# Modulated transformer block with bidirectional state-space mixing, Fourier mixing and expert routing

A Trainium2 kernel in Tile, and a series of changes to it. Each change is traced through the code, then its result is given.

The kernel normalises and modulates 512 tokens and a 256-token context, splits each operand into a high and a low part, and accumulates the first projection in eight waves over the 1024-deep contraction. In each wave after wave 0 `gemv` forms the modulation columns `modc`, `make_h` and `make_c` form the modulated inputs, and `mm3` adds three matmuls to each PSUM accumulator; a two-direction state-space scan, Fourier mixing, gates and routed experts follow. Working buffers are `S` tiles, one at a time per numbered tag, while PSUM is shared as five `mm` and three `sd` tiles, and a tile receives its slot at its first write. Read and write dependencies between engines are tracked automatically. `in_order` and `hold` add edges that keep chosen stretches of the compute engines' streams in program order.

## The inputs

The reference program's inputs, by name, type and shape:

~~~text
x: float32 [1, 512, 1024]
c: float32 [1, 1024]
ctx: float32 [1, 256, 1024]
c_ctx: float32 [1024]
w_mod: float32 [1, 1024, 6144]
b_mod: float32 [1, 6144]
norm_mix_pre: float32 [1, 1024]
norm_mix_post: float32 [1, 1024]
norm_ffn_pre: float32 [1, 1024]
norm_ffn_post: float32 [1, 1024]
w_in: float32 [1, 1024, 6704]
conv_w: float32 [1, 3, 2560]
conv_b: float32 [1, 2560]
dt_bias: float32 [1, 2, 24]
a_log: float32 [1, 2, 24]
d_skip: float32 [1, 24]
ssd_norm: float32 [1, 1536]
w_fourier: float32 [1, 512, 1024]
w_ssd_out: float32 [1, 1536, 1024]
b_gate: float32 [1, 2, 1024]
w_out: float32 [1, 1024, 1024]
w_router: float32 [1, 1024, 16]
w_e_gate: float32 [1, 16, 1024, 1024]
w_e_up: float32 [1, 16, 1024, 1024]
w_e_down: float32 [1, 16, 1024, 1024]
~~~

## The kernel

This version passes the check below. Parts that the changes do not touch are left out, as marked.

~~~python
from contextlib import ExitStack
import numpy as np
import concourse.bass as bass
import concourse.tile as tile
from concourse import mybir
from concourse._compat import with_exitstack
F32 = mybir.dt.float32
F32R = mybir.dt.float32r
BF16 = mybir.dt.bfloat16
I32 = mybir.dt.int32
AF = mybir.ActivationFunctionType
ALU = mybir.AluOpType
AX = mybir.AxisListType
P = 128
T = 512
TC = 256
D = 1024
KT = 8
G = 4
HG = 6
NH = 24
NCH = 4
NE = 16
CAP = 64
EPS = 1e-6
NEG = -1e30
_COLS = {}
def _col_layout():
    off = 0
    for name, n in (("gain1", 8), ("bsh1", 8), ("bsc1", 8), ("bmod2", 32), ("post1", 8), ("pre2", 8),
                    ("post2", 8), ("cw0", 20), ("cw1", 20), ("cw2", 20), ("cb", 20), ("ssdn", 12),
                    ("bgate", 16), ("dskip", 12), ("cc", 16)):
        _COLS[name] = (off, n)
        off += n
    return off
_NCOL = _col_layout()
WARM = 36
CUTS = ((0, 1024, 2048), (0, 1024, 2048), (0, 1024, 2048), (0, 512, 1024, 1536, 2048))
WARM0 = (22, 2, 4)
PAT = ["sfsfsfsfsfsfsfss"] * 4
ND = 4 * 258 + 2 * P + 257
def _ap(ap, offset, dims):
    return bass.AP(tensor=ap.tensor, offset=ap.offset + offset, ap=dims)
@with_exitstack
def block_kernel(ctx: ExitStack, tc: tile.TileContext, a: dict, out: bass.AP):
    nc = tc.nc
    sync, act, dve, pool, pe = nc.sync, nc.scalar, nc.vector, nc.gpsimd, nc.tensor
    engines = {e.engine for e in (act, dve, pool, pe)}
    cp = ctx.enter_context(tc.tile_pool(name="const", bufs=1))
    sp = ctx.enter_context(tc.tile_pool(name="slab", bufs=1))
    tp = ctx.enter_context(tc.tile_pool(name="tmp", bufs=2))
    dp = ctx.enter_context(tc.tile_pool(name="dscr", bufs=1, space=bass.MemoryType.DRAM))
    pm = ctx.enter_context(tc.tile_pool(name="pmm", bufs=5, space=bass.MemoryType.PSUM))
    ps = ctx.enter_context(tc.tile_pool(name="psd", bufs=3, space=bass.MemoryType.PSUM))
    def S(name, slot):
        return sp.tile([P, 2048], F32, name=name, tag=f"S{slot}")
    def MM(name):
        return pm.tile([P, 512], F32, name=name, tag="mm")
    def SD(name):
        return ps.tile([P, 512], F32, name=name, tag="sd")
    def R(ap):
        return ap.bitcast(F32R)
    def v(t, off, *dims):
        n = int(np.prod(dims))
        s = t[:, off:off + n]
        if len(dims) == 2:
            return s.rearrange("p (a b) -> p a b", b=dims[1])
        if len(dims) == 3:
            return s.rearrange("p (a b c) -> p a b c", b=dims[1], c=dims[2])
        return s
    def in_order(first, engines=engines):
        ins = nc.cur_bb.bb.instructions
        k = next(k for k in reversed(range(len(ins))) if ins[k] is first)
        last = {}
        for i in ins[k:]:
            if i.engine in engines:
                if i.engine in last:
                    tc.add_manual_dep(i, last[i.engine].name,
                                      mybir.DependencyInfo(mybir.DependencyClass.NoSync, mybir.DependencyReason.DATA),
                                      reason="order")
                last[i.engine] = i
    def hold_order(begin, engines_):
        last = {}
        for i in nc.cur_bb.bb.instructions[begin:]:
            if i.engine in engines_:
                if i.engine in last:
                    tc.add_manual_dep(i, last[i.engine].name,
                                      mybir.DependencyInfo(mybir.DependencyClass.NoSync, mybir.DependencyReason.DATA),
                                      reason="order")
                last[i.engine] = i
    def hold(begin, anchors):
        for i in nc.cur_bb.bb.instructions[begin:]:
            for a in anchors:
                if i.engine == a.engine:
                    tc.add_manual_dep(i, a.name, mybir.DependencyInfo(mybir.DependencyClass.NoSync, mybir.DependencyReason.DATA),
                                      reason="order")
    cols = cp.tile([P, _NCOL], F32, name="cols")
    def col(name, i=0, n=1):
        o, m = _COLS[name]
        return cols[:, o + i:o + i + n]
    xT = [S(f"xT{i}", i) for i in range(2)]
    act.dma_start(cols, a["cols"])
    for i in range(4):
        sync.dma_start(xT[i // 2][:, 1024 * (i % 2):1024 * (i % 2) + 1024], a["xT"][i // 2][:, 1024 * (i % 2):1024 * (i % 2) + 1024])
    misc = S("misc", 20)
    rowc = misc[:, 1952:2048]
    wmod = []
    wav = []
    def load_wave(j):
        w = S(f"wmod{j}", 5 + j % 3)
        sync.dma_start(w, a["wmod1"][j])
        wmod.append(w)
        w = S(f"wav{j}", 21 + j % 2)[:, 0:640]
        sync.dma_start(w, a["w_wave"][j])
        wav.append(w)
    load_wave(0)
    load_wave(1)
    cT = S("cT", 3)
    sync.dma_start(cT, a["ctxT"])
    sync.dma_start(rowc, a["rowc"])
    mats = cp.tile([P, 2 * P + 64], F32, name="mats")
    ones, ident = mats[:, 0:P], mats[:, P:2 * P]
    iota = mats[:, 2 * P:2 * P + 64]
    dts_ = S("dts", 19)
    U, L, SLs, SUs = [dts_[:, 1536 + P * i:1536 + P * i + P] for i in range(4)]
    pool.memset(ones, 1.0)
    for m, sgn, base, op in ((ident, 1, 0, ALU.is_equal), (U, 1, 0, ALU.is_ge), (L, -1, 0, ALU.is_ge),
                             (SLs, -1, -1, ALU.is_ge), (SUs, 1, -1, ALU.is_ge)):
        pool.affine_select(out=m, in_=ones, pattern=[[sgn, P]], compare_op=op, fill=0.0, base=base,
                           channel_multiplier=-sgn)
    pool.iota(iota, pattern=[[1, 64]], base=0, channel_multiplier=0, allow_small_or_imprecise_dtypes=True)
    Ub = cp.tile([P, P], BF16, name="Ub")
    onesb = cp.tile([P, P], BF16, name="onesb")
    zerob = cp.tile([P, P], BF16, name="zerob")
    pool.memset(zerob, 0.0)
    pool.tensor_copy(Ub, U)
    pool.tensor_copy(onesb, ones)
    sel = cp.tile([P, 2], F32, name="sel")
    dve.tensor_add(sel, ident[:, 0:2], ident[:, 32:34])
    dve.tensor_add(sel, sel, ident[:, 64:66])
    dve.tensor_add(sel, sel, ident[:, 96:98])
    act.activation(misc[:, 1280:1281], ones[:, 0:1], AF.Silu)
    cc = v(misc, 1024, 8, 32)
    pool.memset(cc, 0.0)
    act.activation(cc[:, :, 0:2], col("cc", 0, 16).rearrange("p (k e) -> p k e", e=2), AF.Silu)
    rs = S("rs", 18)
    rtok = cp.tile([P, 4, 6], F32, name="rtok")
    nhalf = cp.tile([P, 4], F32, name="nhalf")
    pool.memset(nhalf, -0.5)
    pss = MM("pss")
    prs = MM("prs")
    wc_ps = [SD(f"w0c_{i}") for i in range(2)]
    def rstd_tok(y, ssum, m, t, n):
        dve.tensor_scalar(m, ssum, 1.0 / n, EPS, op0=ALU.mult, op1=ALU.add)
        newton(y, m, t)
    def newton(y, m, t, between=()):
        pool.tensor_tensor(y, m, nhalf[:, 0:y.shape[-1]], op=ALU.pow)
        for f in between:
            f()
    def bcast_rows(dst, src, n):
        for c in range(n):
            pe.matmul(dst[:, 128 * c:128 * c + 128], lhsT=src[:, c:c + 1].to_broadcast([P, P]), rhs=ident,
                      start=True, stop=True)
    zero = rs[:, 1536:1792].bitcast(BF16)
    pool.memset(rs[:, 1536:1792], 0.0)
    def sum_squares(pss, src, slots, w):
        q = [S(f"sq{w}{i}", slots[i]) for i in range(len(src))]
        sq = [t[:, 1024 * k:1024 * k + 1024] for t in q for k in range(2)]
        n = len(sq) - 1
        for i, p in enumerate(sq):
            act.activation(p, src[i // 2][:, 1024 * (i % 2):1024 * (i % 2) + 1024], AF.Square)
            for h in range(512, w - 1, -256) if w == 256 else (512,):
                dve.tensor_add(p[:, 0:h], p[:, 0:h], p[:, h:2 * h])
            if 0 < i < n:
                dve.tensor_add(sq[0][:, 0:w], sq[0][:, 0:w], p[:, 0:w])
        for c in range(w // 128):
            for k in (0, n):
                pe.matmul(pss[:, c:c + 1], lhsT=sq[k][:, 128 * c:128 * c + 128], rhs=ones[:, 0:1], start=(k == 0), stop=(k == n))
    bsc1p = dts_[:, 1392:1400]
    dve.tensor_scalar_add(bsc1p, col("bsc1", 0, 8), 1.0)
    gps = SD("gps")
    modc = v(dts_, 1400, 8, 4)
    def gemv_rows(j):
        w = wmod[j]
        for r in range(2):
            for g in range(4):
                kt = 4 * r + g
                pe.matmul(gps[32 * g:32 * g + 32, 0:256], lhsT=cc[:, kt, :], rhs=w[:, 256 * kt:256 * kt + 256],
                          start=(r == 0), stop=(r == 1))
        gsb = tp.tile([P, 256], F32, name=f"gsb{j}", tag="xw")
        act.copy(gsb, gps[:, 0:256])
        return gsb
    def gemv_cols(j, gsb):
        for s in range(2):
            pe.matmul(gps[:, 256 + 4 * j + 2 * s:258 + 4 * j + 2 * s], lhsT=gsb[:, 128 * s:128 * s + 128], rhs=sel,
                      start=True, stop=True)
    def gemv_mod(j):
        dve.tensor_scalar_add(modc[:, j, 0:2], gps[:, 256 + 4 * j:258 + 4 * j], col("bsh1", j))
        dve.tensor_scalar(modc[:, j, 2:4], gps[:, 258 + 4 * j:260 + 4 * j], bsc1p[:, j:j + 1], col("gain1", j),
                          op0=ALU.add, op1=ALU.mult)
    def gemv(j):
        gemv_cols(j, gemv_rows(j))
        gemv_mod(j)
    rsb = rs[:, 0:768]
    wl_ps = [MM(f"w0_{i}") for i in range(5)]
    def warm(dst, n):
        for _ in range(n):
            pe.matmul(dst, lhsT=zerob, rhs=zerob[:, None, :].to_broadcast([P, 4, P]), start=True, stop=True)
    def split(hi, lo, src):
        act.copy(hi, src)
        dve.tensor_sub(lo, src, hi.bitcast(F32))
    wavs = {}
    def wave_weights(j):
        wavs[j] = S(f"wavs{j}", (8, 9, 17)[j % 3])
        split(R(wavs[j][:, 0:640]), R(wavs[j][:, 640:1280]), wav[j])
    warm(wl_ps[4], 1)
    first = nc.cur_bb.bb.instructions[-1]
    warm(wl_ps[4], WARM0[0])
    sum_squares(pss, xT, (2, 4), 512)
    gsb0 = gemv_rows(0)
    rstd_tok(rtok[:, 0, 0:4], pss[:, 0:4], rtok[:, 1, 0:4], rtok[:, 2, 0:4], D)
    wave_weights(0)
    warm(wl_ps[4], WARM0[1])
    bcast_rows(prs, rtok[:, 0, 0:4], 4)
    gemv_cols(0, gsb0)
    warm(wl_ps[4], WARM0[2])
    hhi = [S(f"hhi{i}", 10 + i) for i in range(2)]
    hlo = [S(f"hlo{i}", 12 + i) for i in range(2)]
    chi, clo = S("chi", 14), S("clo", 15)
    def HH(kt):
        return R(v(hhi[kt // 4], 512 * (kt % 4), 512))
    def HL(kt):
        return R(v(hlo[kt // 4], 512 * (kt % 4), 512))
    def CH(kt):
        return R(v(chi, 256 * kt, 256))
    def CL(kt):
        return R(v(clo, 256 * kt, 256))
    def make_h(j):
        xs = v(xT[j // 4], 512 * (j % 4), 512)
        dve.tensor_mul(xs, xs, rsb[:, 0:512])
        dve.tensor_scalar(xs, xs, modc[:, j, 2:3], modc[:, j, 0:1], op0=ALU.mult, op1=ALU.add)
        act.copy(HH(j), xs)
        dve.tensor_sub(HL(j), xs, HH(j).bitcast(F32))
    def first_h():
        xs = v(xT[0], 0, 512)
        dve.tensor_mul(xs, xs, prs)
        gemv_mod(0)
        act.activation(HH(0), xs, AF.Identity, bias=modc[:, 0, 0:1], scale=modc[:, 0, 2:3])
        dve.tensor_scalar(xs, xs, modc[:, 0, 2:3], modc[:, 0, 0:1], op0=ALU.mult, op1=ALU.add)
        act.copy(rsb[:, 0:512], prs)
        dve.tensor_sub(HL(0), xs, HH(0).bitcast(F32))
    def make_c(j):
        if j == 0:
            begin = len(nc.cur_bb.bb.instructions)
            sum_squares(wc_ps[0], [cT], (2,), 256)
            hold(begin, h0)
            rstd_tok(rtok[:, 0, 4:6], wc_ps[0][:, 0:2], rtok[:, 1, 4:6], rtok[:, 2, 4:6], D)
            bcast_rows(wc_ps[1], rtok[:, 0, 4:6], 2)
            act.copy(rsb[:, 512:768], wc_ps[1][:, 0:256])
            for i in range(2):
                pe.matmul(wc_ps[i], lhsT=zero[:, 0:128], rhs=zero, start=True, stop=False)
        cs = v(cT, 256 * j, 256)
        dve.tensor_mul(cs, cs, rsb[:, 512:768])
        dve.tensor_scalar(cs, cs, modc[:, j, 3:4], modc[:, j, 1:2], op0=ALU.mult, op1=ALU.add)
        act.copy(CH(j), cs)
        dve.tensor_sub(CL(j), cs, CH(j).bitcast(F32))
    def mm3(dst, wh, wl, kt, hi, lo, nk=KT, start=True, stop=True):
        pe.matmul(dst, lhsT=wh, rhs=hi, start=(kt == 0 and start), stop=False)
        pe.matmul(dst, lhsT=wh, rhs=lo, start=False, stop=False)
        pe.matmul(dst, lhsT=wl, rhs=hi, start=False, stop=(kt == nk - 1 and stop))
    def conv(psum, ct, dst, rows, width):
        with tc.high_priority():
            act.activation(dst, psum, AF.Identity, bias=col("cb", ct), scale=col("cw1", ct))
            d3 = dst.rearrange("p (r w) -> p r w", w=width)
            p3 = psum.rearrange("p (r w) -> p r w", w=width)
            dve.scalar_tensor_tensor(d3[:, :, 1:width], p3[:, :, 0:width - 1], col("cw0", ct), d3[:, :, 1:width],
                                     op0=ALU.mult, op1=ALU.add)
            dve.scalar_tensor_tensor(d3[:, :, 0:width - 1], p3[:, :, 1:width], col("cw2", ct), d3[:, :, 0:width - 1],
                                     op0=ALU.mult, op1=ALU.add)
            act.activation(dst, dst, AF.Silu)
    CT_OF = lambda g, i: g * 3 + i if i < 3 else (12 + g if i == 3 else 16 + g)
    raw = []
    def wtile(idx, slot=None):
        if not raw:
            raw.append(S("raw", 7))
        w = raw[0][:, 1024 * (idx % 2):1024 * (idx % 2) + 1024]
        sync.dma_start(w, a["w_rest"][idx])
        hl = S(f"whl{idx}", (9, 18)[idx % 2] if slot is None else slot)
        with tc.high_priority():
            split(R(hl[:, 0:1024]), R(hl[:, 1024:2048]), w)
        return R(hl[:, 0:1024]), R(hl[:, 1024:2048])
    def proj_tile(idx, lat, ctxp=None):
        whi, wlo = wtile(idx)
        for kt in range(KT):
            wh = whi[:, 128 * kt:128 * kt + 128]
            wl = wlo[:, 128 * kt:128 * kt + 128]
            mm3(lat, wh, wl, kt, HH(kt), HL(kt))
            if ctxp is not None:
                mm3(ctxp, wh, wl, kt, CH(kt), CL(kt))
    A = [S("A0", 16)]
    wc = [wc_ps[i // 2][:, 256 * (i % 2):256 * (i % 2) + 256] for i in range(4)]
    def wave_ctx(j):
        make_c(j)
        for i in range(4):
            wh, wl = R(wavs[j][:, 128 * i:128 + 128 * i]), R(wavs[j][:, 640 + 128 * i:768 + 128 * i])
            mm3(wc[i], wh, wl, j, CH(j), CL(j), start=False, stop=(i % 2 == 1))
    first_h()
    in_order(first)
    h0 = nc.cur_bb.bb.instructions[-2:]
    for j in range(KT):
        if j + 2 < KT:
            load_wave(j + 2)
        if j + 1 < KT:
            begin = len(nc.cur_bb.bb.instructions)
            gemv(j + 1)
            make_h(j + 1)
            wave_weights(j + 1)
            if j == 0:
                hold(begin, h0)
        w = wavs[j]
        if j == 0:
            for n, (l, x) in enumerate(((0, HH(0)), (640, HH(0)), (0, HL(0)))):
                for i in range(5):
                    pe.matmul(wl_ps[i], lhsT=R(w[:, l + 128 * i:l + 128 + 128 * i]), rhs=x, start=(n == 0), stop=False)
        else:
            for i in range(5):
                mm3(wl_ps[i], R(w[:, 128 * i:128 + 128 * i]), R(w[:, 640 + 128 * i:768 + 128 * i]), j, HH(j), HL(j))
        if j > 0:
            wave_ctx(j - 1)
    wave_ctx(KT - 1)
    B = [S("B0", 17)]
    def conv_group(g, i, lat, ctxp):
        dst = A[g][:, 512 * i:512 * i + 512] if i < 4 else B[g][:, 0:512]
        conv(lat, CT_OF(g, i), dst, 8, 64)
        for k in range(len(ctxp)):
            j = i + 1 - len(ctxp) + k
            conv(ctxp[k], CT_OF(g, j), B[g][:, 512 + 256 * j:768 + 256 * j], 1, 256)
    for i in range(5):
        conv_group(0, i, wl_ps[i], wc[i:i + 1])
    wdr, wdt = S("wdr", 5), S("wdt", 6)
    sync.dma_start(wdr[:, 0:384], a["w_dt"])
    wd3 = v(wdt, 0, KT, 96)
    split(R(wd3[:, :, 0:48]), R(wd3[:, :, 48:96]), v(wdr, 0, KT, 48))
    dtT = S("dtT", 4)
    pdt, pdc = MM("pdt"), MM("pdc")
    sel48 = dts_[0:96, 1432:1480]
    pool.tensor_add(sel48, ident[0:96, 0:48], ident[0:96, 48:96])
    for p, hi, lo, n in ((pdt, HH, HL, 512), (pdc, CH, CL, 256)):
        for kt in range(KT):
            for x in (hi, lo):
                pe.matmul(p[0:96, 0:n], lhsT=R(wd3[:, kt]), rhs=x(kt), start=(kt == 0 and x is hi),
                          stop=(kt == KT - 1 and x is lo))
    with tc.high_priority():
        act.copy(dtT[0:96, 0:512], pdt[0:96, :])
        act.copy(dtT[0:96, 512:768], pdc[0:96, 0:256])
        dtp = SD("dtp")
        for c in range(6):
            pe.matmul(dtp[:, 48 * c:48 * c + 48], lhsT=dtT[0:96, 128 * c:128 * c + 128], rhs=sel48, start=True, stop=True)
        dt, dta, q, pl = [dts_[:, 288 * i:288 * i + 288] for i in range(4)]
        acum, rowsb = dts_[:, 1152:1344], q[0:96, 0:256]
        w3 = lambda t: t.rearrange("p (c e) -> p c e", e=48)
        arow = dts_[:, 1344:1392]
        dve.tensor_tensor(w3(dt), dtp[:, 0:288].rearrange("p (c e) -> p c e", e=48),
                          rowc[:, None, 0:48].to_broadcast([P, 6, 48]), op=ALU.add)
        dve.scalar_tensor_tensor(dta, dt, -1.0, dt, op0=ALU.mult, op1=ALU.min)
        act.activation(dta, dta, AF.Exp)
        first = nc.cur_bb.bb.instructions[-1]
# ... lines 368 to 374 left out
        NT = 6
        dve.tensor_scalar(pl, q, 2.0 / (2 * NT + 1), None, op0=ALU.mult)
        for k in range(NT - 1, 0, -1):
            dve.scalar_tensor_tensor(pl, pl, 2.0 / (2 * k + 1), q, op0=ALU.add, op1=ALU.mult)
        dve.tensor_scalar_add(pl, pl, 2.0)
        dve.tensor_mul(pl, pl, dta)
        dve.scalar_tensor_tensor(dt, dt, 0.0, pl, op0=ALU.max, op1=ALU.add)
        dve.tensor_tensor(w3(dta), w3(dt), arow[:, None, :].to_broadcast([P, 6, 48]), op=ALU.mult)
        dts = w3(dt)
        csm = v(misc, 1472, 2, 4, 24)
# ... lines 385 to 390 left out
        pc4 = v(pc, 0, 4, 96)
        for k, (m, lo) in enumerate(((U, 0), (L, 24), (SLs, 0), (SUs, 24))):
            pe.matmul(pc[:, 96 * k:96 * k + 96], lhsT=m, rhs=dtl[:, :, lo:lo + 24], start=True, stop=True)
        act.copy(acum, pc[:, 0:192])
        wst = v(misc, 1280, 2, 4, 24)
        act.activation(wst.rearrange("p d c h -> p (d c h)"), pc[:, 192:384], AF.Exp)
        dve.tensor_tensor(wst, wst, dts[:, 0:4].rearrange("p c (d h) -> p d c h", d=2), op=ALU.mult)
        dve.tensor_sub(csf, csf, acum)
        pt = SD("pt")
# ... lines 400 to 403 left out
        c0, c1 = dta3[:, 4], dta3[:, 5]
        pe.matmul(pk[:, 0, 0:24], lhsT=SLs, rhs=c0[:, 0:24], start=True, stop=False)
        pe.matmul(pk[:, 0, 0:24], lhsT=ones, rhs=c1[:, 0:24], start=False, stop=True)
        pe.matmul(pk[:, 1, 0:24], lhsT=SLs, rhs=c1[:, 0:24], start=True, stop=True)
        pe.matmul(pk[:, 0, 24:48], lhsT=SUs, rhs=c0[:, 24:48], start=True, stop=True)
        pe.matmul(pk[:, 1, 24:48], lhsT=SUs, rhs=c1[:, 24:48], start=True, stop=False)
        pe.matmul(pk[:, 1, 24:48], lhsT=ones, rhs=c0[:, 24:48], start=False, stop=True)
        wcx = v(misc, 1856, 2, 48)
        act.activation(wcx, pk, AF.Exp)
        dve.tensor_mul(wcx, wcx, dts[:, 4:6])
        prow = SD("prow")
        for d in range(2):
            pe.transpose(prow[0:96, 128 * d:128 * d + 128], acum[:, 96 * d:96 * d + 96], ident)
        act.copy(rowsb, prow[0:96, 0:256])
        rowd = dp.tile([2, 96, 128], F32, name="rowd")
        sync.dma_start(rowd.rearrange("d c t -> c d t"), rowsb.rearrange("c (d t) -> c d t", d=2))
    def run(work):
        for _ in work:
            pass
    def ssd(g):
        X = A[g]
# ... lines 425 to 427 left out
        with tc.high_priority():
            for c in range(6):
                p = SD(f"ptr{g}_{c}")
                for i in range(4):
                    src = X[:, 512 * i + 128 * c:512 * i + 128 * c + 128] if c < 4 else \
                        B[g][:, 512 + 256 * i + 128 * (c - 4):512 + 256 * i + 128 * (c - 3)]
                    pe.transpose(p[:, 128 * i:128 * i + 128], src, ident)
                dst = xb[:, 512 * c:512 * c + 512] if c < 4 else Hs[c - 4][:, 1536:2048]
                act.copy(dst, p)
        tok = lambda c: xb[:, 512 * c:512 * c + 512] if c < 4 else Hs[c - 4][:, 1536:2048]
        H = lambda d, c: Hs[d][:, 384 * c:384 * c + 384]
        def weighted(w, c, name):
            t = tp.tile([P, 384], F32, name=name, tag="xw")
            dve.tensor_tensor(t.rearrange("p (h q) -> p h q", h=HG),
                              tok(c)[:, 0:384].rearrange("p (h q) -> p h q", h=HG),
                              w[:, :, None].to_broadcast([P, HG, 64]), op=ALU.mult)
            return t
        for d in range(2):
            p = SD(f"pcs{g}_{d}")
            for c in range(2):
                t = weighted(wcx[:, c, 24 * d + HG * g:24 * d + HG * g + HG], 4 + c, f"xwc{g}{d}{c}")
                pe.matmul(p[:, 0:384], lhsT=tok(4 + c)[:, 384:512], rhs=t, start=(c == 0), stop=(c == 1))
            act.copy(H(d, 0 if d == 0 else 3), p[:, 0:384])
        for k in range(3):
            for d in range(2):
                c, n = (k, k + 1) if d == 0 else (3 - k, 2 - k)
                t = weighted(wst[:, d, c, HG * g:HG * g + HG], c, f"xw{g}{d}{c}")
                p = SD(f"pst{g}_{d}{c}")
                pe.matmul(p[:, 0:384], lhsT=tok(c)[:, 384:512], rhs=t, start=True, stop=True)
                hn = H(d, n)
                dve.tensor_tensor(hn.rearrange("p (h q) -> p h q", h=HG), H(d, c).rearrange("p (h q) -> p h q", h=HG),
                                  cdec[:, c, 24 * d + HG * g:24 * d + HG * g + HG][:, :, None].to_broadcast([P, HG, 64]),
                                  op=ALU.mult)
                dve.tensor_add(hn, hn, p[:, 0:384])
        pcb = SD(f"pcb{g}")
# ... lines 463 to 465 left out
        cb = tp.tile([P, 512], F32, name=f"cb{g}", tag="cb")
        act.copy(cb, pcb)
        for i in range(3):
            act.activation(X[:, 512 * i:512 * i + 512], X[:, 512 * i:512 * i + 512], AF.Copy,
                           scale=col("dskip", 3 * g + i))
        def decays(c):
            for b in range(2):
                hs = HG * g + 3 * b
                rm = S(f"rm{g}{c}{b}", (21, 22, 23, 8)[2 * (c % 2) + b])
                rb, mk = v(rm, 0, 2, 3, 128), v(rm, 768, 2, 3, 128)
                sync.dma_start(rb, _ap(rowd, (24 * c + hs) * 128, [[0, P], [96 * 128, 2], [1, 3 * 128]]))
                pool.affine_select(out=mk[:, 0], in_=rb[:, 0], pattern=[[0, 3], [1, 128]], compare_op=ALU.is_ge,
                                   fill=NEG, base=0, channel_multiplier=-1)
                pool.affine_select(out=mk[:, 1], in_=rb[:, 1], pattern=[[0, 3], [-1, 128]], compare_op=ALU.is_ge,
                                   fill=NEG, base=0, channel_multiplier=1)
                dve.tensor_tensor(mk, mk, csm[:, :, c, hs:hs + 3][:, :, :, None].to_broadcast([P, 2, 3, 128]), op=ALU.add)
                mf = mk.rearrange("p d h t -> p (d h t)")
                act.activation(mf, mf, AF.Exp)
                rf = rb.rearrange("p d h t -> p (d h t)")
                act.activation(rf, rf, AF.Exp)
                dve.tensor_add(mk[:, 0], mk[:, 0], mk[:, 1])
                dve.tensor_tensor(mk[:, 0], mk[:, 0], cb[:, None, 128 * c:128 * c + 128].to_broadcast([P, 3, 128]),
                                  op=ALU.mult)
                rv = rb.rearrange("p d h t -> p (d h) t")
                dve.tensor_tensor(rv, rv, CTm[:, None, 128 * c:128 * c + 128].to_broadcast([P, 6, 128]), op=ALU.mult)
                yield mk[:, 0], rb
        def products(c, parts):
            py = SD(f"py{g}{c}")
            for b, (mk, rb) in enumerate(parts):
                for hb in range(3):
                    h = 3 * b + hb
                    i, j = divmod(h, 2)
                    for k, (l, r) in enumerate(((tok(c), mk), (H(0, c), rb[:, 0]), (H(1, c), rb[:, 1]))):
                        pe.matmul(py[64 * j:64 * j + 64, 128 * i:128 * i + 128], lhsT=l[:, 64 * h:64 * h + 64], rhs=r[:, hb],
                                  start=(k == 0), stop=(k == 2))
            yv = X[:, 0:1536].rearrange("p (i t) -> p i t", i=3)[:, :, 128 * c:128 * c + 128]
            dve.tensor_add(yv, yv, v(py, 0, 3, 128))
# ... lines 503 to 505 left out
        for c in range(NCH):
            nxt = list(decays(c + 1)) if c + 1 < NCH else None
            yield
            products(c, parts)
# ... lines 510 to 512 left out
    def zgate(g, base):
        for i in range(3):
            p = MM(f"z{g}{i}")
            proj_tile(base + i, p)
            sz = tp.tile([P, 512], F32, name=f"sz{g}{i}", tag="sz")
# ... lines 518 to 520 left out
            sq = tp.tile([P, 512], F32, name=f"sq{g}{i}", tag="sz")
            act.activation(sq, y, AF.Square)
            if g == 0 and i == 0:
                pool.tensor_copy(ssqy, sq)
            else:
                pool.tensor_add(ssqy, ssqy, sq)
            yield
    def xbc_tiles(g):
        base = 8 * (g - 1)
        A.append(S(f"A{g}", g - 1))
        B.append(S(f"B{g}", (17, 3)[g % 2]))
        cps = None
        for i in range(5):
            p = MM(f"pj{g}{i}")
            if i in (0, 2):
                cps = MM(f"pjc{g}{i}")
            q2 = cps[:, 256 * (i % 2):256 * (i % 2) + 256] if i < 4 else None
            proj_tile(base + i, p, q2)
            conv_group(g, i, p, [cps[:, 256 * k:256 * k + 256] for k in range(2)] if i in (1, 3) else [])
            yield
    crow = misc[:, 0:1024]
    sync.dma_start(crow, _ap(a["crow"], 0, [[0, P], [1, D]]))
    act.activation(crow, crow, AF.Silu)
    mod2 = cp.tile([P, 32], F32, name="mod2")
    def mod_cols(ps_):
        for p in ps_:
            w = S(f"wm2_{p}", 21 + p % 2)
            sync.dma_start(w, a["wmod2"][p])
            for s in range(2):
                wv = w[:, 1024 * s:1024 * s + 1024]
                dve.scalar_tensor_tensor(wv, wv, 1.0, crow, op0=ALU.mult, op1=ALU.mult,
                                         accum_out=mod2[:, 2 * p + s:2 * p + s + 1])
    uT = S("uT", 14)
    u3 = v(uT, 0, 4, 512)
    def fourier_in():
        for i in range(4):
            p = MM(f"uf{i}")
            proj_tile(24 + i, p)
            act.copy(u3[:, i], p)
            yield
    def weave(pattern, main, fill):
        for ch in pattern:
            next(main if ch == "s" else fill, None)
        run(main)
        run(fill)
    fills = {}
    def chained(*works):
        for w in works:
            yield from w
    for g in range(G):
        weave(PAT[g], ssd(g), chained(*([zgate(g - 1, 8 * g - 3)] if g else []), *([xbc_tiles(g + 1)] if g + 1 < G else [fourier_in()])))
    dft = S("dft", 17)
    sync.dma_start(dft[:, 0:ND], a["dft"])
    C128, S128 = dft[:, 1032:1160], dft[:, 1160:1288]
    alt = dft[0:1, 1288:1545]
# ... lines 576 to 595 left out
    v256 = tp.tile([1, 512], F32, name="v256", tag="sz")
    act.copy(v256, p[0:1, :])
    fh, fl = S("fh", 14), S("fl", 15)
    for g in range(4):
# ... lines 600 to 607 left out
        ta = tp.tile([P, 257], F32, name=f"ta{g}", tag="xw")
        act.copy(ta, pa[:, 0:257])
        ft = tp.tile([P, 512], F32, name=f"ft{g}", tag="cb")
# ... lines 611 to 615 left out
    def gate(idx, j, ba, dst):
        p = MM(f"gt{idx}")
        proj_tile(idx, p)
        act.activation(dst, p, AF.Sigmoid, bias=col("bgate", 8 * ba + j))
# ... lines 620 to 629 left out
    rsty = tp.tile([P, 512], F32, name="rsty", tag="cb")
# ... lines 631 to 642 left out
    mrow = tp.tile([32, 128], F32, name="mrow", tag="sz")
    act.copy(mrow, pmr[0:32, 0:128])
    modd = dp.tile([32, 128], F32, name="modd")
# ... lines 646 to 651 left out
    sel16 = cp.tile([P, NE], F32, name="sel16")
# ... lines 653 to 658 left out
    lb = cp.tile([P, NE], F32, name="lb")
# ... lines 660 to 681 left out
    def mix_step(dst, w, c, kt):
        l, l2 = R(mv(mh, kt)[:, 128 * c:128 * c + 128]), R(mv(ml, kt)[:, 128 * c:128 * c + 128])
        rh, rl = [t[:, 512 * (kt % 2):512 * (kt % 2) + 512] for t in w[kt // 2]]
        pe.matmul(dst, lhsT=l, rhs=rh, start=(kt == 0), stop=False)
        pe.matmul(dst, lhsT=l, rhs=rl, start=False, stop=False)
        pe.matmul(dst, lhsT=l2, rhs=rh, start=False, stop=(kt == KT - 1))
    nxt = [51]
    def next_unit(slot=None):
        nxt[0] += 1
        return wtile(nxt[0] - 1, slot)
# ... lines 692 to 721 left out
    st = cp.tile([P, 4, 2], F32, name="st")
    affs = cp.tile([P, 2, 2, 32], F32, name="affs")
# ... lines 724 to 726 left out
    ssq = cp.tile([P, 5, 2, 2], F32, name="ssq")
    rsd = cp.tile([P, 5, 2], F32, name="rsd")
    rtmp = cp.tile([P, 2, 2], F32, name="rtmp")
    work, mix1 = {}, {}
    def half(c, n, p):
        junk = tp.tile([P, 512], F32, name=f"jm{c}{n}", tag="sz")
        act.activation(junk, p, AF.Square, scale=D ** -0.5, accum_out=ssq[:, c, 0, n:n + 1])
        h = tv(h2, c)[:, 512 * n:512 * n + 512]
        if n == 0:
            dve.tensor_mul(h, p, G1[:, 0:512])
        else:
            act.copy(h, p)
            pool.tensor_mul(h, h, G1[:, 512:1024])
    def rsqrt(step, lo, hi, between=()):
        y, m, t = rsd[:, step, lo:hi], rtmp[:, 0, lo:hi], rtmp[:, 1, lo:hi]
        dve.scalar_tensor_tensor(m, ssq[:, step, lo:hi, 0], EPS, ssq[:, step, lo:hi, 1], op0=ALU.add, op1=ALU.add)
        newton(y, m, t, between)
    def residual(c):
        x, h = tv(hx, c), tv(h2, c)
        if not work:
            wk = S("wk", 7)
            work.update({i: wk[:, 1024 * (i % 2):1024 * (i % 2) + 1024] for i in range(NCH)})
        for n in range(2):
            sl = slice(512 * n, 512 * n + 512)
            dve.scalar_tensor_tensor(x[:, sl], h[:, sl], rsd[:, c, 0:1], x[:, sl], op0=ALU.mult, op1=ALU.add)
            junk = tp.tile([P, 512], F32, name=f"jx{c}{n}", tag="sz")
            act.activation(junk, x[:, sl], AF.Square, scale=D ** -0.5, accum_out=ssq[:, c + 1, 1, n:n + 1])
    def transposed(c):
        for n in range(2):
            p = SD(f"hTp{c}{n}")
            for k in range(4):
                o = 512 * n + 128 * k
                pe.transpose(p[:, 128 * k:128 * k + 128], tv(hx, c)[:, o:o + 128], ident)
            o = work[c][:, 512 * n:512 * n + 512]
            if n == 0 and c == NCH - 1:
                dve.tensor_copy(o, p)
            else:
                act.copy(o, p)
    lg = {}
    def logits(c):
        lg[c] = MM(f"lg{c}")
        for n in range(2):
            for g in range(4):
                kt = 4 * n + g
                pe.matmul(lg[c][32 * g:32 * g + 32, 0:128], lhsT=wr[:, kt], rhs=work[c][:, 128 * kt:128 * kt + 128],
                          start=(n == 0), stop=(n == 1))
    def summed(c):
        lp = tp.tile([P, 128], F32, name=f"lp{c}", tag="sz")
        act.copy(lp, lg[c][:, 0:128])
        pe.matmul(lg[c][:, 128:128 + NE], lhsT=lp, rhs=sel16, start=True, stop=True)
    def softmax(c):
        def negmax_exp():
            dve.tensor_reduce(st[:, c, 0:1], aff[c], axis=AX.X, op=ALU.max, negate=True)
            act.activation(aff[c], aff[c], AF.Exp, bias=st[:, c, 0:1], accum_out=st[:, c, 1:2])
        return (lambda: dve.scalar_tensor_tensor(aff[c], lg[c][:, 128:128 + NE], rsd[:, c + 1, 1:2], lb, op0=ALU.mult,
                                                 op1=ALU.add),
                negmax_exp,
                lambda: dve.reciprocal(st[:, c, 1:2], st[:, c, 1:2]),
                lambda: dve.tensor_scalar_mul(aff[c], aff[c], st[:, c, 1:2]))
    def by_expert(c):
        k = c % 2
        pe.transpose(lg[c][0:48, 256:384], affs[:, k].rearrange("p h e -> p (h e)")[:, 0:48], ident)
        act.copy(tk[:, 128 * k:128 * k + 128], lg[c][0:48, 256:384])
    def second_norm(c):
        act.activation(tv(h2, c), tv(hx, c), AF.Copy, scale=rsd[:, c + 1, 1:2])
    def second_half(c, lo=0, hi=KT):
        if lo == 0:
            mix1[c] = MM(f"mix1{c}")
        for kt in range(lo, hi):
            mix_step(mix1[c], wo1, c, kt)
    tk = tp.tile([48, 256], F32, name="tk", tag="cb")
    best = tp.tile([48, 65], F32, name="best", tag="xw")
# ... lines 799 to 863 left out
    b2 = tp.tile([NE, 2, 65], F32, name="b2", tag="sz")
    dve.tensor_copy(b2[:, 0], best[32:48])
    dve.tensor_tensor(b2[:, 1], best[0:NE], b2[:, 0, 64::-1], op=ALU.min)
    thr = cp.tile([NE, 1], F32, name="thr")
    dve.tensor_reduce(thr, b2[:, 1], axis=AX.X, op=ALU.max)
    dg = cp.tile([NE, NE], F32, name="dg")
# ... lines 870 to 873 left out
    ge = cp.tile([P, 4, 2, NE], BF16, name="ge")
# ... lines 875 to 889 left out
    slot = cp.tile([P, 4, NE], F32, name="slot")
    sl2 = tp.tile([P, 4, 2, NE], F32, name="sl2", tag="sz")
    dve.tensor_tensor(sl2, v(ppos, 0, 4, 2, NE), ge, op=ALU.mult)
    dve.scalar_tensor_tensor(slot, sl2[:, :, 0], -1.0, sl2[:, :, 1], op0=ALU.add, op1=ALU.add)
    NP = NE // 2
    acc = []
    FIRST = (21, 22, 23, 8, 10, 11, 12, 13, 14, 16, 0, 3, 9, 4, 6, 5, 1, 2, 20, 21, 22, 23, 10, 11)
    RING = (12, 13, 14, 16, 0, 3, 9, 4, 1, 2, 20, 21, 22, 23, 10, 11)
    ring = [0]
    def ring_tile(name):
        i = ring[0]
        ring[0] += 1
        return S(name, FIRST[i] if i < len(FIRST) else RING[(i - len(FIRST)) % len(RING)])
    def weights(kind, q):
        tiles = {}
        for k in range(4):
            for e in range(2):
                tiles[k, e] = ring_tile(f"{kind}{q}{k}{e}")
            cuts = CUTS[k] if kind == "w_ed" and q == NP - 1 else (0, 2048)
            for lo, hi in zip(cuts, cuts[1:]):
                for e in range(2):
                    sync.dma_start(tiles[k, e][:, lo:hi], a[kind][2 * q + e, k][:, lo:hi])
        return tiles
    def expert_mm(w, xe, pout):
        for kt in range(KT):
            for n in range(2):
                for e in range(2):
                    o = 1024 * (kt % 2) + 512 * n
                    pe.matmul(pout[n][64 * e:64 * e + 64, :], lhsT=xe[:, kt, 64 * e:64 * e + 64],
                              rhs=w[kt // 2, e][:, o:o + 512], start=(kt == 0), stop=(kt == KT - 1))
    fst = cp.tile([P, 7, 4], F32, name="fst")
# ... lines 921 to 950 left out
    def scatter_last(m, ys, pT):
        for i in range(2):
# ... lines 953 to 960 left out
            for c in range(2):
                junk = tp.tile([P, 256], F32, name=f"jk{m}{i}{c}", tag="sz")
# ... lines 963 to 968 left out
    def scaled(ys, lo, hi, pd, afs):
        yh_, yl_ = ys[:, lo:hi], ys[:, 1024 + lo:1024 + hi]
        act.activation(R(yh_), pd, AF.Copy, scale=afs)
        dve.scalar_tensor_tensor(R(yl_), pd, afs, yh_, op0=ALU.mult, op1=ALU.subtract)
# ... lines 973 to 975 left out
    for q in range(NP):
# ... lines 977 to 981 left out
        hid = [tp.tile([P, 512], F32, name=f"hid{q}{n}", tag="sz") for n in range(2)]
# ... lines 983 to 998 left out
        afs = tp.tile([P, 1], F32, name=f"afs{q}", tag="afs")
# ... lines 1000 to 1002 left out
        for n in range(2):
# ... lines 1004 to 1006 left out
            hidT.append(v(tp.tile([P, 512], F32, name=f"hidT{q}{n}", tag="cb"), 0, 4, 128))
# ... lines 1008 to 1011 left out
        pT = [tp.tile([P, 256], F32, name=f"pTs{q}{i}", tag="xw") for i in range(2)]
# ... lines 1013 to 1050 left out
def _dft():
    r = np.arange(P)
    p = np.arange(256).reshape(2, P).T
    k = np.arange(257)
    ang = 2 * np.pi / 512 * ((p[:, :, None] * k) % 512)
    m = 2 * np.pi / P * ((r[:, None] * r[None, :]) % P)
    pad = lambda t: np.pad(t, ((0, 0), (0, 0), (0, 1))).reshape(P, -1)
    alt = np.zeros((P, 257))
    alt[0] = 1.0 - 2.0 * (k % 2)
    dft = np.concatenate([pad(np.cos(ang)), pad(np.sin(ang)), np.cos(m) / 256, np.sin(m) / 256, alt], 1)
    return dft.astype(np.float32)
def _layout(x, c, ctx, c_ctx, w_mod, b_mod, norm_mix_pre, norm_mix_post, norm_ffn_pre, norm_ffn_post,
# ... lines 1063 to 1066 left out
    A = {}
# ... lines 1068 to 1109 left out
def kernel(**inputs):
# ... lines 1111 to 1115 left out
    for name, a in _layout(**inputs).items():
        arrays[f"in_{name}_dram"] = a
        args[name] = nc.dram_tensor(f"in_{name}_dram", a.shape, mybir.dt.from_np(a.dtype), kind="ExternalInput").ap()
    out = nc.dram_tensor("out_0_dram", (T, D), F32, kind="ExternalOutput").ap()
# ... lines 1120 to 1124 left out
~~~

## The check

Each version is built for the chip and then run in the instruction-level simulator with its race detector on. The run must end, and the outputs must be finite and agree with the reference within bounds. A version can fail by a data race (a PSUM bank conflict among them), a semaphore race, a deadlock, NaN or inf, wrong values, a read of memory that it has not written, or a refusal by the build. The simulator fills memory that was never written with NaN and refuses most reads of bytes that still belong to an earlier tile. Tile gives a tile its slot at its first write; tiles of one tag take their slots in the order in which the code first writes them, while other ready work may be reordered; a deadlock over slots is found when the kernel is built.

## Change 1, to the kernel above

This one passes the check and is taken as given; a later change starts from it.

~~~diff
--- before.py
+++ after.py
@@ -154,8 +154,25 @@
         dve.tensor_scalar(m, ssum, 1.0 / n, EPS, op0=ALU.mult, op1=ALU.add)
         newton(y, m, t)
     def newton(y, m, t, between=()):
-        pool.tensor_tensor(y, m, nhalf[:, 0:y.shape[-1]], op=ALU.pow)
-        for f in between:
+        fill = iter(between)
+        def step(f, *args, **kw):
+            f(*args, **kw)
+            next(fill, lambda: None)()
+        def myy():
+            if y.shape[-1] == 1:
+                step(dve.scalar_tensor_tensor, t, y, m, y, op0=ALU.mult, op1=ALU.mult)
+            else:
+                step(dve.tensor_mul, t, y, m)
+                step(dve.tensor_mul, t, t, y)
+        step(dve.tensor_scalar, y.bitcast(I32), m.bitcast(I32), -0.5, float(0x5F1FFFF9), op0=ALU.mult, op1=ALU.add)
+        myy()
+        step(dve.tensor_scalar, t, t, -0.703952253, 0.703952253 * 2.38924456, op0=ALU.mult, op1=ALU.add)
+        step(dve.tensor_mul, y, y, t)
+        myy()
+        step(dve.tensor_scalar, m, t, 0.375, -1.25, op0=ALU.mult, op1=ALU.add)
+        step(dve.tensor_mul, t, t, m)
+        dve.scalar_tensor_tensor(y, t, 1.875, y, op0=ALU.add, op1=ALU.mult)
+        for f in fill:
             f()
     def bcast_rows(dst, src, n):
         for c in range(n):
~~~

## Change 2, to the kernel above

~~~diff
--- before.py
+++ after.py
@@ -304,7 +304,8 @@
         for i in range(4):
             wh, wl = R(wavs[j][:, 128 * i:128 + 128 * i]), R(wavs[j][:, 640 + 128 * i:768 + 128 * i])
             mm3(wc[i], wh, wl, j, CH(j), CL(j), start=False, stop=(i % 2 == 1))
-    first_h()
+    load_wave(1)
+    make_h(0)
     in_order(first)
     h0 = nc.cur_bb.bb.instructions[-2:]
     for j in range(KT):
@@ -318,13 +319,8 @@
             if j == 0:
                 hold(begin, h0)
         w = wavs[j]
-        if j == 0:
-            for n, (l, x) in enumerate(((0, HH(0)), (640, HH(0)), (0, HL(0)))):
-                for i in range(5):
-                    pe.matmul(wl_ps[i], lhsT=R(w[:, l + 128 * i:l + 128 + 128 * i]), rhs=x, start=(n == 0), stop=False)
-        else:
-            for i in range(5):
-                mm3(wl_ps[i], R(w[:, 128 * i:128 + 128 * i]), R(w[:, 640 + 128 * i:768 + 128 * i]), j, HH(j), HL(j))
+        for i in range(5):
+            mm3(wl_ps[i], R(w[:, 128 * i:128 + 128 * i]), R(w[:, 640 + 128 * i:768 + 128 * i]), j, HH(j), HL(j))
         if j > 0:
             wave_ctx(j - 1)
     wave_ctx(KT - 1)
~~~

The change replaces `first_h()` with `load_wave(1)` and `make_h(0)`, and gives wave 0 the same `mm3` loop over `wl_ps` as the other waves. Two things are to be checked: whether `modc[:, 0]` and `rsb[:, 0:512]` are written before `make_h(0)` reads them, and whether `wmod[j]` and `wav[j]` hold wave j for every j.

`rsb` is `rs[:, 0:768]`. Above `make_h(0)` the only write into `rs` is `pool.memset(rs[:, 1536:1792], 0.0)`. The line that fills columns 0 to 511, `act.copy(rsb[:, 0:512], prs)`, stands in `first_h`, and so does the only call that writes `modc[:, 0]`, `gemv_mod(0)`. `first_h` is now defined and never called. `make_h(0)` begins with `dve.tensor_mul(xs, xs, rsb[:, 0:512])`, which reads 512 columns of `rs` that nothing has written. `modc[:, 0]` is unwritten as well, but its read is the next statement on the same engine and takes `xs` from this multiply, so `rs` is met first.

`load_wave(1)` still runs after `load_wave(0)` near the top, and every call appends. The lists become waves 0, 1, 1, 2, 3 and so on, so `wmod[j]` and `wav[j]` hold wave j - 1 for j from 2 to 7. That second fault gives wrong values from `gemv(2)` on, after the read above.

The run stops at the unwritten columns of `rs`. A chip would multiply `xT` by leftover bytes.

Verdict: it reads memory that it has not written, or goes out of bounds.

Result: the version read memory that it had not written, or went out of bounds.

~~~text
RuntimeError: Attempt to read data for sbuf tensor rs_114 (id: 21) accessed memory that's uninitialized
~~~

## Change 3, on top of change 1

~~~diff
--- before.py
+++ after.py
@@ -36,7 +36,7 @@
 _NCOL = _col_layout()
 WARM = 36
 CUTS = ((0, 1024, 2048), (0, 1024, 2048), (0, 1024, 2048), (0, 512, 1024, 1536, 2048))
-WARM0 = (22, 2, 4)
+WARM0 = (24, 4, 8)
 PAT = ["sfsfsfsfsfsfsfss"] * 4
 ND = 4 * 258 + 2 * P + 257
 def _ap(ap, offset, dims):
@@ -99,9 +99,10 @@
         o, m = _COLS[name]
         return cols[:, o + i:o + i + n]
     xT = [S(f"xT{i}", i) for i in range(2)]
-    act.dma_start(cols, a["cols"])
     for i in range(4):
         sync.dma_start(xT[i // 2][:, 1024 * (i % 2):1024 * (i % 2) + 1024], a["xT"][i // 2][:, 1024 * (i % 2):1024 * (i % 2) + 1024])
+        if i == 0:
+            sync.dma_start(cols, a["cols"])
     misc = S("misc", 20)
     rowc = misc[:, 1952:2048]
     wmod = []
@@ -114,7 +115,6 @@
         sync.dma_start(w, a["w_wave"][j])
         wav.append(w)
     load_wave(0)
-    load_wave(1)
     cT = S("cT", 3)
     sync.dma_start(cT, a["ctxT"])
     sync.dma_start(rowc, a["rowc"])
@@ -145,8 +145,6 @@
     act.activation(cc[:, :, 0:2], col("cc", 0, 16).rearrange("p (k e) -> p k e", e=2), AF.Silu)
     rs = S("rs", 18)
     rtok = cp.tile([P, 4, 6], F32, name="rtok")
-    nhalf = cp.tile([P, 4], F32, name="nhalf")
-    pool.memset(nhalf, -0.5)
     pss = MM("pss")
     prs = MM("prs")
     wc_ps = [SD(f"w0c_{i}") for i in range(2)]
@@ -197,27 +195,23 @@
     dve.tensor_scalar_add(bsc1p, col("bsc1", 0, 8), 1.0)
     gps = SD("gps")
     modc = v(dts_, 1400, 8, 4)
-    def gemv_rows(j):
+    def gemv(j, between=()):
         w = wmod[j]
         for r in range(2):
             for g in range(4):
                 kt = 4 * r + g
                 pe.matmul(gps[32 * g:32 * g + 32, 0:256], lhsT=cc[:, kt, :], rhs=w[:, 256 * kt:256 * kt + 256],
                           start=(r == 0), stop=(r == 1))
+        for f in between:
+            f()
         gsb = tp.tile([P, 256], F32, name=f"gsb{j}", tag="xw")
         act.copy(gsb, gps[:, 0:256])
-        return gsb
-    def gemv_cols(j, gsb):
         for s in range(2):
             pe.matmul(gps[:, 256 + 4 * j + 2 * s:258 + 4 * j + 2 * s], lhsT=gsb[:, 128 * s:128 * s + 128], rhs=sel,
                       start=True, stop=True)
-    def gemv_mod(j):
         dve.tensor_scalar_add(modc[:, j, 0:2], gps[:, 256 + 4 * j:258 + 4 * j], col("bsh1", j))
         dve.tensor_scalar(modc[:, j, 2:4], gps[:, 258 + 4 * j:260 + 4 * j], bsc1p[:, j:j + 1], col("gain1", j),
                           op0=ALU.add, op1=ALU.mult)
-    def gemv(j):
-        gemv_cols(j, gemv_rows(j))
-        gemv_mod(j)
     rsb = rs[:, 0:768]
     wl_ps = [MM(f"w0_{i}") for i in range(5)]
     def warm(dst, n):
@@ -234,12 +228,10 @@
     first = nc.cur_bb.bb.instructions[-1]
     warm(wl_ps[4], WARM0[0])
     sum_squares(pss, xT, (2, 4), 512)
-    gsb0 = gemv_rows(0)
     rstd_tok(rtok[:, 0, 0:4], pss[:, 0:4], rtok[:, 1, 0:4], rtok[:, 2, 0:4], D)
     wave_weights(0)
-    warm(wl_ps[4], WARM0[1])
-    bcast_rows(prs, rtok[:, 0, 0:4], 4)
-    gemv_cols(0, gsb0)
+    gemv(0, (lambda: warm(wl_ps[4], WARM0[1]), lambda: bcast_rows(prs, rtok[:, 0, 0:4], 4),
+             lambda: act.copy(rsb[:, 0:512], prs)))
     warm(wl_ps[4], WARM0[2])
     hhi = [S(f"hhi{i}", 10 + i) for i in range(2)]
     hlo = [S(f"hlo{i}", 12 + i) for i in range(2)]
@@ -258,14 +250,6 @@
         dve.tensor_scalar(xs, xs, modc[:, j, 2:3], modc[:, j, 0:1], op0=ALU.mult, op1=ALU.add)
         act.copy(HH(j), xs)
         dve.tensor_sub(HL(j), xs, HH(j).bitcast(F32))
-    def first_h():
-        xs = v(xT[0], 0, 512)
-        dve.tensor_mul(xs, xs, prs)
-        gemv_mod(0)
-        act.activation(HH(0), xs, AF.Identity, bias=modc[:, 0, 0:1], scale=modc[:, 0, 2:3])
-        dve.tensor_scalar(xs, xs, modc[:, 0, 2:3], modc[:, 0, 0:1], op0=ALU.mult, op1=ALU.add)
-        act.copy(rsb[:, 0:512], prs)
-        dve.tensor_sub(HL(0), xs, HH(0).bitcast(F32))
     def make_c(j):
         if j == 0:
             begin = len(nc.cur_bb.bb.instructions)
@@ -321,7 +305,8 @@
         for i in range(4):
             wh, wl = R(wavs[j][:, 128 * i:128 + 128 * i]), R(wavs[j][:, 640 + 128 * i:768 + 128 * i])
             mm3(wc[i], wh, wl, j, CH(j), CL(j), start=False, stop=(i % 2 == 1))
-    first_h()
+    load_wave(1)
+    make_h(0)
     in_order(first)
     h0 = nc.cur_bb.bb.instructions[-2:]
     for j in range(KT):
@@ -335,13 +320,8 @@
             if j == 0:
                 hold(begin, h0)
         w = wavs[j]
-        if j == 0:
-            for n, (l, x) in enumerate(((0, HH(0)), (640, HH(0)), (0, HL(0)))):
-                for i in range(5):
-                    pe.matmul(wl_ps[i], lhsT=R(w[:, l + 128 * i:l + 128 + 128 * i]), rhs=x, start=(n == 0), stop=False)
-        else:
-            for i in range(5):
-                mm3(wl_ps[i], R(w[:, 128 * i:128 + 128 * i]), R(w[:, 640 + 128 * i:768 + 128 * i]), j, HH(j), HL(j))
+        for i in range(5):
+            mm3(wl_ps[i], R(w[:, 128 * i:128 + 128 * i]), R(w[:, 640 + 128 * i:768 + 128 * i]), j, HH(j), HL(j))
         if j > 0:
             wave_ctx(j - 1)
     wave_ctx(KT - 1)
~~~

The change removes `nhalf` and `first_h`, merges the `gemv` helpers, moves the `cols` load to `sync`, issues `load_wave(1)` later, raises `WARM0`, and uses `make_h(0)` and `mm3` for wave 0. Two things are to be checked: whether `modc[:, 0]` and `rsb[:, 0:512]` are written before `make_h(0)` reads them, and whether `wmod[j]` and `wav[j]` hold wave j for every j.

`gemv(0, ...)` issues eight row matmuls into `gps` and then runs its callables. `bcast_rows(prs, rtok[:, 0, 0:4], 4)` writes four blocks of 128 columns, all 512 of `prs`, and `act.copy(rsb[:, 0:512], prs)` follows it. `gemv` then copies `gsb`, forms `gps[:, 256:260]` with two matmuls and writes the four columns of `modc[:, 0]`. `make_h(0)` stands below and reads within those ranges, so tracked dependencies make it wait. The edges of `in_order(first)` follow program order and cannot oppose these waits.

The calls are `load_wave(0)`, `load_wave(1)`, then `load_wave(j + 2)` for j from 0 to 5: eight appends, waves 0 to 7 in order. Wave 1 is first read by `gemv(1)`, below its load. In pass j the new `wmod` tile reuses the slot of wave j - 1 (in pass 0, a slot not yet used) and the new `wav` tile that of wave j, whose readers are already issued.

`newton` in the version it starts from does not read `nhalf`. `mm3` with `kt` 0 sets `start` on each `wl_ps[i]`. Both places hold.

Verdict: it passes the check.

Result: the version passed the check.

## Change 4, on top of change 3

~~~diff
--- before.py
+++ after.py
@@ -99,10 +99,9 @@
         o, m = _COLS[name]
         return cols[:, o + i:o + i + n]
     xT = [S(f"xT{i}", i) for i in range(2)]
+    act.dma_start(cols, a["cols"])
     for i in range(4):
         sync.dma_start(xT[i // 2][:, 1024 * (i % 2):1024 * (i % 2) + 1024], a["xT"][i // 2][:, 1024 * (i % 2):1024 * (i % 2) + 1024])
-        if i == 0:
-            sync.dma_start(cols, a["cols"])
     misc = S("misc", 20)
     rowc = misc[:, 1952:2048]
     wmod = []
~~~

The change issues the `cols` load from the `act` queue before the four `xT` loads, instead of from `sync` after the first of them. Two things are to be checked: whether every reader of `col(...)` waits for the `cols` load on its new queue, and whether the order that `in_order` and `hold` impose on `act` remains satisfiable with that load at its head.

`cols` is one tile of 216 columns in the `const` pool, and this load is its only printed write. Its readers, such as `act.activation(cc[:, :, 0:2], ...)`, `dve.tensor_scalar_add(bsc1p, col("bsc1", 0, 8), 1.0)`, `gemv` and `conv`, all stand below it. The read-after-write edge belongs to the tile, so each reader waits for this load's completion whichever queue issued it. The Trainium skill, "DMA: Bandwidth & Descriptors", states that the full count of 16 means all data has landed and that the DMA engines themselves wait on no semaphore. `act` can therefore issue the load and later wait for it without waiting on itself.

`in_order(first)` walks `ins[k:]`, where `first` is the first warm matmul, and `hold(begin, h0)` starts later still. The load precedes both ranges and receives no edge from them. It reads an input tensor, takes a slot that no earlier tile used, and writes nothing that the four `xT` loads write, so it has nothing to wait for. Every added edge follows program order, and the `act` stream stays satisfiable.

Verdict: it passes the check.

Result: the version passed the check.

## Change 5, to the kernel above

~~~diff
--- before.py
+++ after.py
@@ -36,7 +36,7 @@
 _NCOL = _col_layout()
 WARM = 36
 CUTS = ((0, 1024, 2048), (0, 1024, 2048), (0, 1024, 2048), (0, 512, 1024, 1536, 2048))
-WARM0 = (22, 2, 4)
+WARM0 = (24, 4, 8)
 PAT = ["sfsfsfsfsfsfsfss"] * 4
 ND = 4 * 258 + 2 * P + 257
 def _ap(ap, offset, dims):
~~~

The change raises the three `WARM0` counts, so more zero matmuls are issued into `wl_ps[4]` around the first norm and `gemv_cols(0, gsb0)`. Two things are to be checked: whether wave 0's first matmul into `wl_ps[4]` overwrites whatever the warm matmuls leave there, and whether `pss`, `prs` and the five `wl_ps` tiles can all obtain the five `mm` slots in first-write order.

`warm` issues `pe.matmul(dst, lhsT=zerob, ...)` with `start=True, stop=True`, and `zerob` was filled by `pool.memset(zerob, 0.0)`. The calls now make 1 + 24 + 4 + 8 = 37 such matmuls into `wl_ps[4]`, each leaving 512 columns of zeros. Wave 0 then writes the same 128 partitions and 512 columns with `start=(n == 0)`, true in its first pass. The Trainium skill, "PSUM — Partial Sum Buffer", says that the first matmul of a group clears the written bits of its 2 KiB bank and overwrites. The tile is exactly one bank, so the count leaves no residue and touches no other tile.

Through wave 0, seven tiles share the five `mm` slots. Their first writes come in the order `wl_ps[4]`, `pss`, `prs`, `wl_ps[0]`, `wl_ps[1]`, `wl_ps[2]`, `wl_ps[3]`. The first five fill the slots. `pss` is last read in `rstd_tok`, and `prs` by `act.copy(rsb[:, 0:512], prs)` in `first_h`; both reads are issued before wave 0 and wait on none of its matmuls. Their two slots therefore become free for `wl_ps[2]` and `wl_ps[3]`.

Verdict: it passes the check.

Result: the version passed the check.

## Change 6, on top of change 3

~~~diff
--- before.py
+++ after.py
@@ -209,6 +209,7 @@
         for s in range(2):
             pe.matmul(gps[:, 256 + 4 * j + 2 * s:258 + 4 * j + 2 * s], lhsT=gsb[:, 128 * s:128 * s + 128], rhs=sel,
                       start=True, stop=True)
+    def gemv_mod(j):
         dve.tensor_scalar_add(modc[:, j, 0:2], gps[:, 256 + 4 * j:258 + 4 * j], col("bsh1", j))
         dve.tensor_scalar(modc[:, j, 2:4], gps[:, 258 + 4 * j:260 + 4 * j], bsc1p[:, j:j + 1], col("gain1", j),
                           op0=ALU.add, op1=ALU.mult)
~~~

The change inserts `def gemv_mod(j):` before the last two statements of `gemv`, so that the two writes of `modc` form a function of their own. Two things are to be checked: whether every name in the body of `gemv_mod` resolves in its new scope, and whether `modc[:, j]` is written before `make_h(j)` and `make_c(j)` read it.

The body of `gemv_mod` uses `dve`, `gps`, `col`, `bsc1p` and `modc`, all names of `block_kernel` that are bound above, the module's `ALU`, and `j`, its own parameter. It uses neither `w` nor `gsb`, the locals of `gemv`. Every name resolves, and the definition is valid.

The new `def` line also ends the body of `gemv` after the two matmuls into `gps[:, 256 + 4 * j + 2 * s:...]`. `gemv` does not call `gemv_mod`, and the callers `gemv(0, ...)` and `gemv(j + 1)` do not either, so the two statements that write `modc` never run. `modc` is `v(dts_, 1400, 8, 4)`, columns 1400 to 1431 of `dts`. Its neighbours stop short of it: `bsc1p` covers 1392 to 1399, and `U`, `L`, `SLs` and `SUs` begin at 1536.

`make_h(0)` first multiplies by `rsb[:, 0:512]`, which a callable of `gemv(0, ...)` has filled. Its second statement takes `modc[:, 0, 2:3]` and `modc[:, 0, 0:1]`, columns 1402 and 1400, as scale and shift. This is the first read of `modc`, and those columns of `dts` were never written. A chip would use leftover bytes there.

Verdict: it reads memory that it has not written, or goes out of bounds.

Result: the version read memory that it had not written, or went out of bounds.

~~~text
RuntimeError: Attempt to read data for sbuf tensor dts_89 (id: 14) accessed memory that's uninitialized
~~~
